# A change to a kernel

A Trainium2 kernel in Tile. Each change is traced through the code before it is run; then its result is given, and at the end why.

## The inputs

From the reference program:

~~~python
D_MODEL = 1024
BATCH = 1
SEQ = 256
DEPTH = 2
N_A_LAYERS = DEPTH // 2
N_B_LAYERS = DEPTH - N_A_LAYERS
EPS = 1e-6
PLE_DIM = 256
D_FF = ((8 * D_MODEL // 3 + 255) // 256) * 256
A_KEY_DIM = 128
A_HEADS = D_MODEL // A_KEY_DIM
A_VAL_DIM = D_MODEL // A_HEADS
A_WIDTH = A_HEADS * A_KEY_DIM
A_CHUNK = 64
B_HEADS = 16
B_NOPE = 128
B_ROPE = 64
B_VDIM = 128
B_Q_LORA = 512
B_KV_LORA = 256
Q_BLOCK = 128
ROPE_THETA = 10000.0
HEAD_DIM = 64
MOBA_HEADS = D_MODEL // (2 * HEAD_DIM)
NSA_HEADS = D_MODEL // (2 * HEAD_DIM)
NSA_KV_GROUPS = 2
NSA_HPG = NSA_HEADS // NSA_KV_GROUPS
MOBA_BLOCK = 256
MOBA_TOPK = 3
CMP_LEN = 32
CMP_STRIDE = 16
SLC_BLOCK = 64
SLC_TOPN = 16
WINDOW = 512
Q_CHUNK = 128
RMS_EPS = 1e-6
NEG = -1e9
FORCE_BONUS = 1e4
MOBA_W = MOBA_HEADS * HEAD_DIM
NSA_W = NSA_HEADS * HEAD_DIM
KV_W = NSA_KV_GROUPS * HEAD_DIM
SPLITS = [MOBA_W] * 4 + [NSA_W] + [KV_W] * 6 + [3 * NSA_HEADS] + [NSA_W]
D_IN = sum(SPLITS)
_drawn_inputs = setup_inputs
def setup_inputs(seed=0):
    out = dict(first_inputs(seed))
    for name, value in second_inputs(seed + 1).items():
        if name != "x":
            out[name + "_2"] = value
    return out
def setup_inputs(seed=0):
    import zlib
    import numpy as np
    out = dict(_drawn_inputs(seed))
    spreads = {}
    factors = {'a_out_gain': 4.461,
     'kv_norm_in': 8.0,
     'kv_latent_norm': 8.0,
     'b_q_norm': 8.0,
     'b_ada_2': 2.849,
     'pe_k_2': 8.0}
    for name, (base, spread) in spreads.items():
        noise = np.random.default_rng([zlib.crc32(name.encode()), seed]).standard_normal(out[name].shape)
        drawn = base * np.exp(spread * noise) if base else spread * noise
        out[name] = __import__('jax').numpy.asarray(drawn.astype(out[name].dtype))
    for name, factor in factors.items():
        out[name] = (out[name] * factor).astype(out[name].dtype)
    return out
~~~

## The kernel

This version passes the check below. Parts that the changes do not touch are left out, as marked.

~~~python
import math
from contextlib import ExitStack, contextmanager
import numpy as np
import concourse.bass as bass
import concourse.tile as tile
from concourse import bass_isa
from concourse import mybir
from concourse._compat import with_exitstack
F32 = mybir.dt.float32
F32R = mybir.dt.float32r
BF = mybir.dt.bfloat16
I32 = mybir.dt.int32
AF = mybir.ActivationFunctionType
OP = mybir.AluOpType
AX = mybir.AxisListType
D = 1024
FF = 2816
EPS = 1e-6
BIG = 2.0 ** 100
NEGM = -1e30
LAG = 1
AHEAD = 2
HPT = 60
INV_FREQ = [
    1065353216, 1061157137, 1058010522, 1054337179, 1050798235, 1047712803, 1043732615, 1040747895,
    1036831949, 1033475085, 1030116802, 1026341397, 1023510243, 1019364175, 1016180025, 1012562930,
    1008981770, 1005959600, 1001931932, 998911607, 995049016, 991652109, 988353832, 984533390,
    981668463, 977573004, 974350870, 970790693, 967166816, 964208661, 960132947, 957076594]
C_DIST, C_DISTC, C_OKC, C_INVF, C_SGN, C_ID, C_MASK, C_COLS = (
    0, 384, 414, 416, 417, 418, 546, 1314)
def constants():
    c = np.zeros((128, C_COLS), np.float32)
    p = np.arange(128)
    c[:, C_ID:C_ID + 128] = np.eye(128)
    s, t = p[:, None], p[None, :]
    for i, m in enumerate((1, 2, 4, 8, 16)):
        c[:, C_MASK + 128 * i:C_MASK + 128 * (i + 1)] = (
            (s // (2 * m) == t // (2 * m)) & (s % (2 * m) < m) & (t % (2 * m) >= m))
    c[:, C_MASK + 640:C_MASK + 768] = s == t
    for m in (32, 64):
        c[:, C_MASK + 512:C_MASK + 640] += (
            (s // (2 * m) == t // (2 * m)) & (s % (2 * m) < m) & (t % (2 * m) >= m))
    q, k = p[:, None], p[None, :]
    c[:, C_DIST:C_DIST + 128] = c[:, C_DIST + 256:C_DIST + 384] = np.where(q >= k, q - k, BIG)
    c[:, C_DIST + 128:C_DIST + 256] = q + 128 - k
    for a in range(2):
        tt = a * 128 + p
        d = tt[:, None] - (16 * np.arange(15)[None, :] + 31)
        c[:, C_DISTC + 15 * a:C_DISTC + 15 * a + 15] = np.where(d >= 0, d, BIG)
        c[:, C_OKC + a] = tt >= 31
    c[:, C_INVF] = np.array(INV_FREQ, np.uint32).view(np.float32)[p % 32]
    c[:, C_SGN] = np.where(p % 64 < 32, -1.0, 1.0)
    return c
class Step:
    __slots__ = ("load", "tok", "joint", "first", "grp")
    def __init__(self, load, tok, joint, first, grp):
        self.load, self.tok, self.joint, self.first, self.grp = load, tok, joint, first, grp
class Builder:
    def __init__(self, ctx, tc, a, stop=None):
        self.tc, self.nc, self.a, self.stop = tc, tc.nc, a, stop
        pool = lambda n, b, **k: ctx.enter_context(tc.tile_pool(name=n, bufs=b, **k))
        self.const = pool("const", 1)
        self.rawp = pool("raw", 3)
        self.whip = pool("whi", 7)
        self.wlop = pool("wlo", 7)
        self.t4p = pool("t4", 15)
        self.t2p = pool("t2", 5)
        self.h32p = pool("h32", 2)
        self.junkp = pool("junk", 1)
        self.t1p = pool("t1", 3)
        self.pp = pool("P", 4)
        self.ptp = pool("PT", 2)
        self.biasp = pool("bias", 2)
# ... lines 74 to 82 left out
    def psum(self, acc, att):
        if self.banks:
            self.banks.close()
        self.banks, self.split_banks = ExitStack(), att > 2
        self.accp, self.attp, self.trp = [
            self.banks.enter_context(self.tc.tile_pool(name=n, bufs=b, space=bass.MemoryType.PSUM))
            for n, b in (("acc", acc), ("att", att), ("tr", 8 - acc - att))]
    def t4(self, dt=F32, name="t4"):
        return self.t4p.tile([128, 1024], dt, name=name, tag="t4")
    def t4v(self, k, dt=F32, name="t4"):
        return self.t4(dt, name).rearrange("p (k n) -> p k n", k=k)
    def t4hl(self, name):
        return [self.t4v(4, F32R, name) for _ in range(2)]
    def t2(self, dt=F32, name="t2"):
        return self.t2p.tile([128, 512], dt, name=name, tag="t2")
# ... lines 98 to 103 left out
    def acc(self, t=0):
        if t and self.split_banks:
            return self.att()
        return self.accp.tile([128, 512], F32, name="acc", tag="acc")
    def att(self):
        return self.attp.tile([128, 512], F32, name="att", tag="att")
    def tr(self):
        return self.trp.tile([128, 512], F32, name="tr", tag="tr")
    def unit(self, parts, nk, n, order=None, spare=False, pool=False):
        nc = self.nc
        raw = self.rawp.tile([128, 2048], F32, name="raw", tag="raw")[:, :nk * n].rearrange("p (k n) -> p k n", k=nk)
# ... lines 115 to 121 left out
        for k in range(0, nk, per):
            m = min(per, nk - k)
            hl = [p.tile([128, 1024], F32R, name=g, tag=g)[:, :m * n].rearrange("p (k n) -> p k n", k=m)
                  for p, g in (((self.t4p, "t4"),) * 2 if spare else ((self.whip, "whi"), (self.wlop, "wlo")))]
            for src, dst in order or [(lambda r: r,) * 2]:
                x = src(raw[:, k:k + m])
                nc.scalar.copy(out=dst(hl[0]), in_=x)
# ... lines 129 to 137 left out
    def mm3(self, out, l, r, first, last):
        for i, (x, y) in enumerate(((0, 0), (0, 1), (1, 0))):
            self.nc.tensor.matmul(out, lhsT=l[x], rhs=r[y], start=first and i == 0, stop=last and i == 2)
    def mm(self, out, l, r, start=True, stop=True):
        self.nc.tensor.matmul(out, lhsT=l, rhs=r, start=start, stop=stop)
    def add(self, load=None, tok=None, joint=None, first=None):
        self.steps.append(Step(load, tok, joint, first, self.grp))
    @contextmanager
    def group(self, on=True):
        self.ngrp += 1
        keep, self.grp = self.grp, self.ngrp if on else self.grp
        yield
        self.grp = keep
# ... lines 151 to 156 left out
    def event(self):
        due = [d for d in self.dq if d[0] <= 0]
        self.dq = [[d[0] - 1, d[1]] for d in self.dq if d[0] > 0]
        for _, fn in due:
            fn()
    def weave(self, main, extra):
        keep, self.steps = self.steps, []
        main()
        ms, self.steps = self.steps, []
        extra()
        es, n = self.steps, len(ms) - 4
        self.steps = keep
        k = 0
        for i, m in enumerate(ms):
# ... lines 171 to 215 left out
    def setup(self):
        nc, a, const = self.nc, self.a, self.const
        self.idt = const.tile([128, 128], F32, name="idt")
        nc.scalar.dma_start(out=self.idt, in_=a["consts"][:, C_ID:C_ID + 128])
# ... lines 220 to 231 left out
    def setup_rest(self):
        nc, a = self.nc, self.a
        self.C = self.const.tile([128, C_ID], F32, name="C")
        nc.scalar.dma_start(out=self.C, in_=a["consts"][:, :C_ID])
# ... lines 236 to 248 left out
        ps = self.tr()[:, :o]
# ... lines 250 to 255 left out
    def stat(self, t, g, ss):
        junk = self.junkp.tile([128, 512], BF, name="junk", tag="junk")
        self.nc.scalar.activation(out=junk, in_=self.X[t][:, g * 512:(g + 1) * 512], func=AF.Square, scale=D ** -0.5,
                                  accum_out=ss[:, g:g + 1])
    def after(self, t, g, nxt):
        nc, s, X = self.nc, slice(g * 512, (g + 1) * 512), self.X[t]
# ... lines 262 to 267 left out
        if nxt == "final":
            if t == 0 and g == 0:
                self.fn = self.t4(name="fn")
                nc.scalar.dma_start(out=self.fn, in_=self.a["final_norm"][None, :].to_broadcast([128, D]))
# ... lines 272 to 275 left out
        ms, r = self.small(1, "ms"), self.small(1, "r")
        ss = self.ss[t]
        nc.vector.tensor_scalar(out=ms, in0=ss[:, 0:1], scalar1=ss[:, 1:2], scalar2=EPS, op0=OP.add, op1=OP.add)
        nc.gpsimd.tensor_tensor(out=r, in0=ms, in1=self.half[:, :1], op=OP.pow)
        self.r[t] = f = r
        if nxt == "final":
            u, q, f = self.small(1, "u"), self.small(1, "q"), self.small(1, "rq")
            nc.vector.reciprocal(out=ms, in_=ms)
            nc.vector.tensor_scalar(out=u, in0=ss[:, 2:3], scalar1=ss[:, 3:4], scalar2=ms, op0=OP.add, op1=OP.mult)
# ... lines 285 to 288 left out
        if nxt != "plain":
            xs = self.src[t] = self.t4(name="xs")
            for h in range(2):
                hs = slice(h * 512, (h + 1) * 512)
# ... lines 293 to 295 left out
    def rsqrt(self, ss, w=1):
        nc = self.nc
        ms, r = self.small(w, "ms"), self.small(w, "rstd")
        if isinstance(ss, tuple):
            nc.vector.tensor_scalar(out=ms, in0=ss[0], scalar1=ss[1], scalar2=EPS, op0=OP.add, op1=OP.add)
        else:
            nc.vector.tensor_scalar(out=ms, in0=ss, scalar1=EPS, scalar2=None, op0=OP.add)
        nc.gpsimd.tensor_tensor(out=r, in0=ms, in1=self.half[:, :w], op=OP.pow)
        return r
    def rstd(self, src, n):
        junk, ss = self.junkp.tile([128, 512], BF, name="junk", tag="junk"), self.small(1, "ss")
        self.nc.scalar.activation(out=junk[:, :n], in_=src, func=AF.Square, scale=n ** -0.5, accum_out=ss)
        return self.rsqrt(ss)
    def put_T(self, t, src, nk, outs, shift=None):
        nc = self.nc
        for g in range(0, nk, 4):
# ... lines 312 to 315 left out
            for gains, dst in outs:
                h = self.h32p.tile([128, 512], F32, name="h32", tag="h32").rearrange("p (k n) -> p k n", k=4)[:, :m]
                if shift is None:
                    nc.vector.tensor_tensor(out=h, in0=ps[:, :m], in1=gains[:, g:g + m, None].to_broadcast([128, m, 128]),
# ... lines 320 to 327 left out
    def split(self, src, dst):
        self.nc.scalar.copy(out=dst[0], in_=src)
        self.nc.vector.tensor_tensor(out=dst[1], in0=src, in1=dst[0], op=OP.subtract)
    def norm(self, t, gains, shift=None, more=()):
        with self.tc.high_priority(offset=HPT):
# ... lines 333 to 336 left out
    def ffn(self, l, j, nxt, r=None):
# ... lines 338 to 340 left out
        S = {} if r is None else r
# ... lines 342 to 352 left out
        for c in range(6):
            n = 512 if c < 5 else 256
            nk = 1024 // n
            for k0 in range(0, 8, nk):
# ... lines 357 to 363 left out
                def tok(t, w, c=c, k0=k0, n=n, nk=nk):
                    if k0 == 0:
                        ps = [self.acc(t) for _ in range(2 * n // 512)]
                        S["ps", t] = ps, [ps[0][:, :n], ps[-1][:, -n:]]
                    banks, gu = S["ps", t]
                    for k in range(nk):
                        for g, ps in enumerate(banks):
                            self.mm3(ps, self.tsl(self.hT, k0 + k, t), self.cols(w[k], slice(g * 512, (g + 1) * 512)),
                                     k0 + k == 0, k0 + k == 7)
                    if k0 + nk == 8:
                        s, u = self.t2(name="sil"), self.t2(name="au")
                        with self.tc.high_priority(offset=60):
                            nc.scalar.activation(out=s[:, :n], in_=gu[0], func=AF.Silu, scale=S["r", t])
# ... lines 377 to 382 left out
    def residual(self, f, nxt="plain"):
        def fin(t, ps):
            X = self.X[t]
            for g in range(2):
                s = slice(g * 512, (g + 1) * 512)
# ... lines 388 to 394 left out
    def out_proj(self, nk, load, aT, fin, last=2):
        S = {}
        for kp in range(nk // 2):
            def tok(t, w, kp=kp):
                if kp == 0:
                    S[t] = [self.acc(t) for _ in range(2)]
                end = kp == nk // 2 - 1
                for g, k in ((0, 0), (0, 1), (1, 0), (1, 1)) if end else ((0, 0), (1, 0), (0, 1), (1, 1)):
                    self.mm3(S[t][g], aT(kp * 2 + k, t), self.cols(w[k], slice(g * 512, (g + 1) * 512)),
# ... lines 404 to 409 left out
            keep, self.grp = self.grp, self.ngrp if kp >= nk // 2 - last else self.grp
            self.add(lambda kp=kp: load(kp), tok)
            self.grp = keep
    def act_gemm(self, w, c0, n, fin, first=None, K=8, h=None, **how):
        S = {}
# ... lines 415 to 431 left out
    def ple(self, l, nxt):
        nc, a = self.nc, self.a
        S = {}
        gains = self.gcol("norm_gains", l * 32 + 24, 8)
        def load_in():
            S["p"] = self.t4(name="pt")[:, :512].rearrange("p (t n) -> p t n", t=2)
# ... lines 438 to 449 left out
        def tok_in(t, w):
            S["in", t] = self.t4(name="pin")
            ps = [self.acc(t) for _ in range(2)]
            for g in range(2):
                s = slice(g * 512, (g + 1) * 512)
                for k in range(2):
                    self.mm3(ps[g], [x[:, k] for x in S["pT", t]], self.cols(w[k], s), k == 0, k == 1)
                nc.scalar.copy(out=S["in", t][:, s], in_=ps[g])
        def fin(g):
            def f(t, ps):
                s = slice(g * 512, (g + 1) * 512)
                sg, y = self.t2(name="sg"), self.t2(name="y")
                nc.scalar.activation(out=sg, in_=ps, func=AF.Sigmoid, scale=S["r", t])
# ... lines 463 to 465 left out
            return f
        def first(t):
            S["r", t] = self.norm(t, gains)
        self.add(load_in, tok_in, first=first_in)
        with self.group():
            self.act_gemm(a["ple_w_gate"][l], 0, 512, fin(0), first=first)
            self.act_gemm(a["ple_w_gate"][l], 512, 512, fin(1), spare=True)
    def lower_bounds(self):
        nc = self.nc
        lb = self.lb = self.const.tile([128, 24], F32, name="lb")
        l0, l1 = self.gcol("a_lb_logits", 0, 8), self.gcol("a_lb_logits", 8, 8)
        mx = self.small(8, "mx")
        e = self.small(16, "e01")
        nc.vector.tensor_tensor(out=mx, in0=l0, in1=l1, op=OP.max)
        nc.vector.tensor_tensor(out=e[:, :8], in0=l0, in1=mx, op=OP.subtract)
        nc.vector.tensor_tensor(out=e[:, 8:], in0=l1, in1=mx, op=OP.subtract)
        nc.scalar.activation(out=e, in_=e, func=AF.Exp)
        nc.vector.tensor_tensor(out=lb[:, 16:24], in0=e[:, :8], in1=e[:, 8:], op=OP.add)
        nc.vector.reciprocal(out=lb[:, 16:24], in_=lb[:, 16:24])
        nc.vector.tensor_tensor(out=lb[:, 0:8], in0=e[:, :8], in1=lb[:, 16:24], op=OP.mult)
        nc.vector.tensor_scalar(out=lb[:, 8:16], in0=lb[:, 0:8], scalar1=-1.0, scalar2=1.0, op0=OP.mult, op1=OP.add)
    def hgrn(self):
        nc, a = self.nc, self.a
        w = a["a_w_in"][0]
        S = {"v": {}, "sg": {}, "fqk": {}, "og": {}}
        gains = self.gcol("norm_gains", 8, 8)
        def load_masks(_):
            mt = self.t4(name="masks")[:, :768]
            nc.scalar.dma_start(out=mt, in_=a["consts"][:, C_MASK:C_MASK + 768])
            S["masks"] = mt.bitcast(I32).rearrange("p (l n) -> p l n", l=6)
        def fin_v(hg):
            def f(t, ps):
                if t == 0:
                    S["v", hg] = self.t4v(2, name="v")
                nc.scalar.copy(out=S["v", hg][:, t], in_=ps)
            return f
        def fin_g(hg):
            def f(t, ps):
                if t == 0:
                    S["sg", hg] = self.t4v(2, name="sg")
                nc.scalar.activation(out=S["sg", hg][:, t], in_=ps, func=AF.Sigmoid)
            return f
        def feat(hg, h2, kind):
            def joint(wt):
                if kind == "f" and h2 == 0:
                    S["fqk"][hg] = [self.t4v(4, name=n) for n in ("F", "q", "k")]
                fqk = S["fqk"][hg]
                ps = self.acc()
                for i in range(2):
                    for k in range(8):
                        self.mm3(ps[:, i * 256:(i + 1) * 256], self.cols(wt[k], slice(i * 128, (i + 1) * 128)),
                                 [x[:, k] for x in self.hT], k == 0, k == 7)
                psv = ps.rearrange("p (h n) -> p h n", h=2)
                hs = slice(2 * h2, 2 * h2 + 2)
                if kind == "q":
                    nc.scalar.activation(out=fqk[1][:, hs], in_=psv, func=AF.Copy, scale=128.0 ** -0.5)
                    return
                nc.scalar.activation(out=fqk[0][:, hs], in_=psv, func=AF.Sigmoid)
                nc.scalar.activation(out=fqk[2][:, hs], in_=psv, func=AF.Sigmoid, scale=-1.0)
                lb = self.lb
                for i in range(2):
                    h = hg * 4 + 2 * h2 + i
                    nc.vector.tensor_scalar(out=fqk[0][:, 2 * h2 + i], in0=fqk[0][:, 2 * h2 + i],
                                            scalar1=lb[:, 8 + h:9 + h], scalar2=lb[:, h:h + 1],
                                            op0=OP.mult, op1=OP.add)
                    nc.vector.tensor_scalar(out=fqk[2][:, 2 * h2 + i], in0=fqk[2][:, 2 * h2 + i],
                                            scalar1=lb[:, 8 + h:9 + h], scalar2=None, op0=OP.mult)
            return joint
        def chain(hg):
            fqk = S["fqk"][hg]
            F, A, B = (x.rearrange("p h n -> p (h n)") for x in fqk)
            accs = [self.t2(name="sT") for _ in range(2)]
            for t in range(2):
                nc.gpsimd.memset(accs[t], 0.0)
            halves = [slice(b * 64, (b + 1) * 64) for b in range(2)]
            def scores(t):
                ps = self.att()
                for h in range(4):
                    o = h * 256 + t * 128
                    for b, r in enumerate(halves):
                        x = slice(o + b * 64, o + b * 64 + 64)
                        self.mm(ps[r, h * 128 + b * 64:h * 128 + b * 64 + 64], B[:, x], A[:, x])
                return ps
            def keep(t, ps, lev, wide=False):
                for b, r in enumerate(halves):
                    c = slice(0, 128) if wide and b == 0 else r
                    n = c.stop - c.start
                    nc.vector.copy_predicated(out=accs[t].rearrange("p (h n) -> p h n", h=4)[r, :, c],
                                              mask=S["masks"][r, lev, c][:, None, :].to_broadcast([64, 4, n]),
                                              data=ps.rearrange("p (h n) -> p h n", h=4)[r, :, c])
            for t in range(2):
                keep(t, scores(t), 5)
            nc.vector.tensor_tensor(out=A, in0=A, in1=F, op=OP.mult)
            T = F
            coarse = {}
            for lev, m in enumerate((1, 2, 4, 8, 16, 32, 64)):
                if m <= 16:
                    for t in range(2):
                        ps = scores(t)
                        if m < 16:
                            keep(t, ps, lev)
                        else:
                            coarse[t] = ps
                else:
                    for t in range(2):
                        for h in range(4):
                            for b in range(64 // m):
                                o = h * 256 + t * 128 + b * 2 * m
                                q = h * 128 + b * 2 * m
                                self.mm(coarse[t][b * 2 * m:b * 2 * m + m, q + m:q + 2 * m],
                                        B[:, o:o + m], A[:, o + m:o + 2 * m])
                        if m == 64:
                            keep(t, coarse[t], 4, True)
                Tv = T.rearrange("p (b s) -> p b s", s=2)
                nb = 1024 // (2 * m)
                Av = A.rearrange("p (b s m) -> p b s m", s=2, m=m)
                Bv = B.rearrange("p (b s m) -> p b s m", s=2, m=m)
                nc.vector.tensor_tensor(out=Av[:, :, 1], in0=Av[:, :, 1],
                                        in1=Tv[:, :, 0][:, :, None].to_broadcast([128, nb, m]), op=OP.mult)
                nc.vector.tensor_tensor(out=Bv[:, :, 0], in0=Bv[:, :, 0],
                                        in1=Tv[:, :, 1][:, :, None].to_broadcast([128, nb, m]), op=OP.mult)
                if m < 64:
                    T2 = self.t2(name="T")[:, :nb]
                    nc.vector.tensor_tensor(out=T2, in0=Tv[:, :, 0], in1=Tv[:, :, 1], op=OP.mult)
                    T = T2
            ps = self.att()
            for h in range(4):
                self.mm(ps[:, h * 128:(h + 1) * 128], B[:, h * 256:h * 256 + 128], A[:, h * 256 + 128:h * 256 + 256])
            sx = self.t2(name="sx")
            nc.scalar.copy(out=sx, in_=ps)
            S["st", hg] = accs, sx
        def outs(hg):
            accs, sx = S["st", hg]
            S["og"][hg] = self.t4hl("og")
            for t in range(2):
                ps = self.att()
                for h in range(4):
                    s = slice(h * 128, (h + 1) * 128)
                    self.mm(ps[:, s], accs[t][:, s], S["v", hg][:, t, s], True, t == 0)
                    if t:
                        self.mm(ps[:, s], sx[:, s], S["v", hg][:, 0, s], False, True)
                sq, ss, o = self.t2(name="sq"), self.small(4, "ss4"), self.t2(name="o")
                nc.scalar.activation(out=sq, in_=ps, func=AF.Square, scale=128.0 ** -0.5)
                nc.vector.tensor_reduce(out=ss, in_=sq.rearrange("p (h n) -> p h n", h=4), axis=AX.X, op=OP.add)
                r = self.rsqrt(ss, 4)
                nc.vector.tensor_tensor(out=o, in0=ps, in1=S["sg", hg][:, t], op=OP.mult)
                ov = o.rearrange("p (h n) -> p h n", h=4)
                nc.vector.tensor_tensor(out=ov, in0=ov, in1=r[:, :, None].to_broadcast([128, 4, 128]), op=OP.mult)
                self.later(lambda t=t, ov=ov: put(hg, t, ov))
        def put(hg, t, ov):
            pt = self.tr().rearrange("p (k n) -> p k n", k=4)
            for k in range(4):
                nc.tensor.transpose(pt[:, k], ov[:, k], self.idt)
            g = self.gcol("a_out_gain")
            hi, lo = [x[:, :, t * 128:(t + 1) * 128] for x in S["og"][hg]]
            nc.scalar.activation(out=hi, in_=pt, func=AF.Copy, scale=g)
# ... lines 622 to 626 left out
        for hg in range(2):
            for kind, c0 in (("f", 1024), ("q", 0)):
                for h2 in range(2):
                    self.add(lambda c=c0 + hg * 512 + h2 * 256: self.kunit(w, 0, 8, c, 256), None, feat(hg, h2, kind))
            self.add(None, None, lambda _, hg=hg: chain(hg))
            if hg == 0:
                self.add(None, None, lambda _: outs(0))
        self.act_gemm(w, 2560, 512, fin_v(1))
        self.act_gemm(w, 3584, 512, fin_g(1))
        self.add(None, None, lambda _: outs(1))
        self.out_proj(8, lambda kp: self.kunit(a["a_w_out"][0], kp * 2, 2, 0, D),
                      lambda k, t: self.tsl(S["og"][k // 4], k % 4, t), self.residual(1.0))
    def rope_tables(self):
        nc, const = self.nc, self.const
        pi = self.t2(I32, "posi")[:, :256]
        nc.scalar.dma_start(out=pi, in_=self.a["positions"].to_broadcast([128, 256]))
        ang = self.t2(name="ang")[:, :256]
# ... lines 644 to 649 left out
        for name, turn in (("cosT", 0.25), ("sinT", 0.0)):
            n, r = self.t2(name="turns")[:, :256], const.tile([128, 256], F32, name=name)
# ... lines 652 to 665 left out
    def rope(self, ps, scale, dst):
        nc = self.nc
        q, w = self.t1(name="rope0"), self.t1(name="rope1")
        nc.scalar.activation(out=q, in_=ps, func=AF.Copy, scale=scale)
        for o in (0, 32, 64, 96):
            nc.scalar.activation(out=w[o:o + 32], in_=ps[o ^ 32:(o ^ 32) + 32], func=AF.Copy, scale=scale)
# ... lines 672 to 674 left out
    def shared_kv(self):
        nc, a, const = self.nc, self.a, self.const
        S = {}
# ... lines 678 to 686 left out
        def fin(t, ps):
            c = self.t2(name="ckv")
            nc.scalar.activation(out=c[:, :320], in_=ps[:, :320], func=AF.Copy, scale=S["r", t])
            nc.scalar.copy(out=c[:, 320:384], in_=c[:, 256:320])
# ... lines 691 to 704 left out
    def exps(self, ps, bias, P, rs, more=0):
        nc = self.nc
        mx = self.small(2, "mx")
        for t, s in enumerate((slice(0, 128), slice(128, 384))):
            o = s.start + (t + 1) * more
            nc.vector.tensor_tensor_reduce(out=P[:, s], in0=ps[:, o:o + s.stop - s.start], in1=bias[:, s], scale=-1.0,
                                           scalar=3e38, op0=OP.add, op1=OP.min, accum_out=mx[:, t:t + 1])
            nc.scalar.activation(out=P[:, s], in_=P[:, s], func=AF.Exp, scale=-1.0, bias=mx[:, t:t + 1],
                                 accum_out=rs[:, t:t + 1])
    def scaled(self, P, r):
        for t, s in enumerate((slice(0, 128), slice(128, 384))):
            self.nc.vector.tensor_scalar(out=P[:, s], in0=P[:, s], scalar1=r[:, t:t + 1], scalar2=None, op0=OP.mult)
    def softmax(self, ps, bias):
        P, rs, ri = self.prob()[:, :384], self.small(2, "rs"), self.small(2, "ri")
        self.exps(ps, bias, P, rs)
# ... lines 720 to 722 left out
    def pT_of(self, P):
# ... lines 724 to 727 left out
        PT = self.ptp.tile([128, 384], F32, name="PT", tag="PT")
        nc.scalar.copy(out=PT, in_=pt)
        return PT
    def mla(self):
        nc, a = self.nc, self.a
        S = {}
        gains = self.gcol("norm_gains", 32 + 8, 8)
        cqT = [x[:, 0:4] for x in self.hT]
        def make_mask(_):
            cmask = S["mask"] = self.t4(name="cmask")[:, :384]
# ... lines 738 to 741 left out
        def fin_dq(t, ps):
            c = self.t2(name="cq")
            nc.scalar.activation(out=c, in_=ps, func=AF.Copy, scale=S["r", t])
# ... lines 745 to 747 left out
        scale = 192.0 ** -0.5
        def kv_up(g):
            def tok(t, w):
                if t == 0:
                    S["V", g] = self.t4(name="V").rearrange("p (t n) -> p t n", t=2)
# ... lines 753 to 757 left out
            def joint(w):
                KT = S["K", g] = self.t4(name="KT").rearrange("p (h n) -> p h n", h=4)
                for h2 in range(2):
                    ps = self.acc()
                    for i in range(2):
                        for k in range(2):
                            c = (2 * h2 + i) * 256
                            self.mm3(ps[:, i * 256:(i + 1) * 256], self.cols(w[k], slice(c, c + 128)),
                                     [x[:, k] for x in self.ckvT], k == 0, k == 1)
                    nc.vector.tensor_copy(out=KT[:, 2 * h2:2 * h2 + 2], in_=ps.rearrange("p (h n) -> p h n", h=2))
# ... lines 768 to 774 left out
        def q_up(g, h2):
            def joint(w):
                qT = self.t2(name="qT").rearrange("p (h n) -> p h n", h=2)
                ps = self.acc()
                for i in range(2):
                    for k in range(4):
                        self.mm3(ps[:, i * 256:(i + 1) * 256], self.cols(w[k], slice(i * 128, i * 128 + 128)),
                                 [x[:, k] for x in cqT], k == 0, k == 3)
                nc.scalar.activation(out=qT, in_=ps.rearrange("p (h n) -> p h n", h=2), func=AF.Copy, scale=scale)
                pr = self.acc()[:, :256]
                for k in range(4):
                    self.mm3(pr, self.cols(w[k], slice(256, 384)), [x[:, k] for x in cqT], k == 0, k == 3)
                qr = self.t1(name="qr")
                self.rope(pr, scale, qr)
                attend(g, h2, qT, qr)
            return joint
        def attend(g, h2, qT, qr):
            self.run_pending()
            KT, V = S["K", g], S["V", g]
            ps = [self.att()[:, :384] for _ in range(2)]
            rows = [slice(i * 64, (i + 1) * 64) for i in range(2)]
            for t, o, nk in ((0, 0, 128), (1, 128, 256)):
                s = slice(t * 128, (t + 1) * 128)
                for i in range(2):
                    self.mm(ps[i][:, o:o + nk], qT[:, i, s], KT[:, 2 * h2 + i, :nk], True, False)
                for i, r in enumerate(rows):
                    self.mm(ps[i][:, o:o + nk], qr[r, s], self.krT[r, :nk], False, True)
            PT = [self.pT_of(self.softmax(p, S["mask"])) for p in ps]
            def out():
                po = self.att().rearrange("p (h n) -> p h n", h=2)
                for i in range(2):
                    vs = slice((2 * h2 + i) * 128, (2 * h2 + i + 1) * 128)
                    self.mm(po[:, i], V[:, 0, vs], PT[i][:, 0:256], True, False)
                    self.mm(po[:, i, 128:], V[:, 1, vs], PT[i][:, 256:384], False, True)
                if h2 == 0:
                    S["o", g] = self.t4hl("oT")
                self.split(po, [x[:, 2 * h2:2 * h2 + 2] for x in S["o", g]])
# ... lines 812 to 820 left out
        for g in range(4):
            if g > 1:
                up(g)
            for h2 in range(2):
                self.add(lambda g=g, h2=h2: load_q(g * 768 + h2 * 384), None, q_up(g, h2))
        self.add(None, None, lambda _: self.run_pending())
# ... lines 827 to 832 left out
    def ada(self, l):
        nc, a = self.nc, self.a
        S = {}
        w = a["w_ada_2"][l]
        def load(c, kp):
            if c == 0 and kp == 0:
                S["acc"] = {}
            if kp == 0:
                S["acc"][c] = self.t4(name="ada")
                nc.gpsimd.memset(S["acc"][c], 0.0)
                nc.scalar.dma_start(out=S["acc"][c][0:1], in_=a["b_ada_2"][l:l + 1, c * 1024:(c + 1) * 1024])
            raw = self.rawp.tile([128, 2048], F32, name="raw", tag="raw")
# ... lines 845 to 855 left out
        def total(c):
            tot = self.t4(name="tot")
            nc.gpsimd.partition_all_reduce(tot, S["acc"][c], 128, bass_isa.ReduceOp.add)
            if c == 2:
                GP = self.t4(name="GP")
                nc.scalar.dma_start(out=GP, in_=a["g_post_2"][l:l + 1].to_broadcast([128, D]))
# ... lines 862 to 865 left out
            junk = self.t2(name="diag")
            for k in range(8):
                nc.vector.tensor_tensor_reduce(out=junk[:, :128], in0=tot[:, k * 128:(k + 1) * 128], in1=self.idt, scale=1.0,
# ... lines 869 to 872 left out
        for c in range(3):
            for kp in range(4):
                self.add(lambda c=c, kp=kp: load(c, kp), None, joint(c, kp))
            self.add(None, None, lambda _, c=c: total(c))
    def bias(self, slope):
        b = self.biasp.tile([128, 416], F32, name="bias", tag="bias")[:, :414]
# ... lines 879 to 881 left out
    def scores(self, ps, q, k, more=0):
        for t, o, nk in ((0, 0, 128 + more), (1, 128 + more, 256 + more)):
            for p, x, y in zip(ps, q, k):
                self.mm(p[:, o:o + nk], x[:, t * 128:(t + 1) * 128], y[:, :nk])
    def layer2(self, l):
        nc, a = self.nc, self.a
        w, w_out = a["w_in_2"][l], a["w_out_2"][l]
        S = {}
        fm = {}
        def first(t):
            G, sh, _ = self.mod[l]
            self.norm(t, G, sh)
        def fin_vm(t, ps):
            if t == 0:
                S["vm"] = self.t4(name="vm").rearrange("p (t n) -> p t n", t=2)
# ... lines 897 to 900 left out
        for k0, nk in ((0, 3), (3, 3), (6, 2)):
            def tok(t, wt, k0=k0, nk=nk):
# ... lines 903 to 908 left out
                if k0 == 6:
                    vv = S["v", t] = self.t2(name="vsw")
# ... lines 911 to 913 left out
            def joint(wt, k0=k0, nk=nk):
                if k0 == 0:
                    S["kk"] = [self.att() for _ in range(2)]
                for k in range(nk):
                    for i in range(2):
                        self.mm3(S["kk"][i][:, :256], self.cols(wt[k], slice(i * 256, i * 256 + 128)),
                                 [x[:, k0 + k] for x in self.hT], k0 + k == 0, k0 + k == 7)
                if k0 == 6:
                    keys = self.t4(name="keys")
                    S["keys"] = keys[:, :271], keys[:, 512:768]
                    for i in range(2):
                        nc.scalar.copy(out=S["keys"][i][:, -256:], in_=S["kk"][i][:, :256])
# ... lines 926 to 928 left out
        def two(wt):
            ps = self.acc()
            for i in range(2):
                for k in range(8):
                    self.mm3(ps[:, i * 256:(i + 1) * 256], self.cols(wt[k], slice(i * 128, (i + 1) * 128)),
# ... lines 934 to 943 left out
        def load_cmp():
            S["w1"] = []
            w2 = S["w2"] = self.miscp.tile([128, 128], F32, name="w2", tag="w2")
            for b, (n1, n2) in enumerate((("w_ck1_2", "w_ck2_2"), ("w_cv1_2", "w_cv2_2"))):
                w1 = self.t4(name="w1").rearrange("p (j n) -> p j n", j=16)
# ... lines 949 to 953 left out
        def cmp(wt):
            ps = two(wt)
            wins = []
            for b, pe in enumerate(("pe_k_2", "pe_v_2")):
                KD = self.t4(name="KD")[:, :514].rearrange("p (g n) -> p g n", g=2)
                for g in range(2):
                    src = ps[g * 64:(g + 1) * 64, b]
                    nc.scalar.copy(out=KD[0:64, g, 1:257], in_=src)
                    nc.scalar.copy(out=KD[64:128, g, 0:256], in_=src)
                kv = KD[:, :, 1:257].rearrange("p g (i j two) -> p g i j two", i=16, two=2)[:, :, :, :, 0]
                W = self.t2(name="win").rearrange("p (a j g i) -> p a j g i", a=2, j=8, g=2)
                for h in range(2):
                    for g in range(2):
                        nc.vector.tensor_tensor(
                            out=W[:, h, :, g].rearrange("p j i -> p i j"), in0=kv[:, g],
                            in1=self.gcol(pe, l * 16 + 8 * h, 8)[:, None, :].to_broadcast([128, 16, 8]), op=OP.add)
                wins.append(W)
            pp = self.tr()[:, :30]
            rows = [slice(b * 64, (b + 1) * 64) for b in range(2)]
            for j in range(16):
                for b, r in enumerate(rows):
                    h = j // 8
                    self.mm(pp[r].rearrange("p (g i) -> p g i", g=2), S["w1"][b][:, j], wins[b][:, h, j % 8, :, h:h + 15],
# ... lines 977 to 982 left out
            nc.scalar.activation(out=z, in_=z, func=AF.Tanh, scale=math.sqrt(2.0 / math.pi))
# ... lines 984 to 987 left out
            self.mm(pc[:, :30], w2[0:64], z[0:64])
            for g, r in enumerate(rows):
                nc.vector.tensor_copy(out=S["keys"][0][r, :15], in_=pc[r, g * 15:(g + 1) * 15])
            pv = self.tr()
            for g in range(2):
                self.mm(pv[:15, g * 64:(g + 1) * 64], z[64:128, g * 15:(g + 1) * 15], w2[64:128, 0:64])
# ... lines 994 to 997 left out
        def feat(name, h2, fn):
            def joint(wt):
                ps = two(wt)
                if h2 == 0:
                    fm[name] = self.t4v(4, name=name)
                fn(fm[name][:, 2 * h2:2 * h2 + 2], ps)
            return joint
        def ev_q(o, ps):
            nc.scalar.activation(out=o, in_=ps, func=AF.Copy, scale=0.125)
# ... lines 1007 to 1016 left out
        def moba(i):
# ... lines 1018 to 1020 left out
            rows = [slice(h * 64, (h + 1) * 64) for h in range(2)]
            ps = [self.att()[:, :384] for _ in rows]
            self.scores(ps, [q[r, i] for r in rows], [k[r, i] for r in rows])
            for h, r in enumerate(rows):
                PT.append(self.pT_of(self.softmax(ps[h], self.bias(2 * i + h))))
            vs = [slice((2 * i + h) * 64, (2 * i + h + 1) * 64) for h in range(2)]
            def out():
                po = self.att()[:, :256]
                for h, r in enumerate(rows):
                    self.mm(po[r], S["vm"][:, 0, vs[h]], PT[h][:, 0:256], True, False)
                for h, r in enumerate(rows):
                    self.mm(po[r, 128:], S["vm"][:, 1, vs[h]], PT[h][:, 256:384], False, True)
                put_y(i, po, fm["zm"][:, i])
            self.pending = out
        def nsa(i):
# ... lines 1036 to 1038 left out
            rows = [slice(g * 64, (g + 1) * 64) for g in range(2)]
            bias = [self.bias(4 * g + i) for g in range(2)]
            rs, ri = [[self.small(6, n) for _ in rows] for n in ("rs6", "ri6")]
            Ps = [[self.prob() for _ in range(2)] for _ in rows]
            Pcs = [P[0][:, 384:414].rearrange("p (t n) -> p t n", t=2) for P in Ps]
            for b in range(2):
                ps = [self.att() for _ in rows]
                more = 15 * (b == 0)
                self.scores(ps, [q[r, i] for r in rows], [S["keys"][b][r] for r in rows], more)
                if b == 0:
                    for g in range(2):
                        mx = self.small(2, "mxc")
                        for t in range(2):
                            nc.vector.tensor_tensor_reduce(out=Pcs[g][:, t], in0=ps[g][:, 143 * t:143 * t + 15],
                                                           in1=bias[g][:, 384 + 15 * t:399 + 15 * t], scale=-1.0,
                                                           scalar=3e38, op0=OP.add, op1=OP.min, accum_out=mx[:, t:t + 1])
                            nc.scalar.activation(out=Pcs[g][:, t], in_=Pcs[g][:, t], func=AF.Exp, scale=-1.0,
                                                 bias=mx[:, t:t + 1], accum_out=rs[g][:, 4 + t:5 + t])
                for g in range(2):
                    self.exps(ps[g], bias[g], Ps[g][b], rs[g][:, 2 * b:2 * b + 2], more)
            for g in range(2):
# ... lines 1060 to 1068 left out
                nc.vector.tensor_tensor(out=Pcs[g], in0=Pcs[g], in1=ri[g][:, 4:6, None].to_broadcast([128, 2, 15]),
# ... lines 1070 to 1075 left out
            PTc = self.t2(name="PTc").rearrange("p (g n) -> p g n", g=2)[:15]
            nc.scalar.copy(out=PTc, in_=pt)
            def out():
                po = self.att()[:, :256]
                for b in range(2):
                    vs = [slice(b * 152 + g * 64, b * 152 + (g + 1) * 64) for g in range(2)]
                    for g, r in enumerate(rows):
                        self.mm(po[r], S["v", 0][:, vs[g]], PT[b][g][:, 0:256], b == 0, False)
                    for g, r in enumerate(rows):
                        self.mm(po[r, 128:], S["v", 1][:, vs[g]], PT[b][g][:, 256:384], False, False)
                for g, r in enumerate(rows):
                    self.mm(po[r], vc[:15, r], PTc[:, g], False, True)
                put_y(4 + i, po, fm["zn"][:, i])
            self.pending = out
        for h2 in range(2):
            for nm, c0, ev in (("qn", 2048, ev_q), ("zn", 3352, ev_z)):
                self.add(lambda c=c0 + h2 * 128: pair_unit(c), None, feat(nm, h2, ev))
            self.add(None, None, lambda _, h2=h2: [nsa(2 * h2 + i) for i in range(2)])
        for h2 in range(2):
            for nm, c0, ev in (("qm", 0, ev_q), ("km", 512, ev_k), ("zm", 1536, ev_z)):
                self.add(lambda c=c0 + h2 * 256: self.kunit(w, 0, 8, c, 256), None, feat(nm, h2, ev))
            self.add(None, None, lambda _, h2=h2: [moba(2 * h2 + i) for i in range(2)])
        self.add(None, None, lambda _: self.run_pending())
# ... lines 1099 to 1103 left out
                    parts.append((lambda r, g=g: r[g * 64:(g + 1) * 64], w_out[o:o + 128].rearrange("(k p) n -> p k n", p=64)))
                return self.unit(parts, 2, D)
            return self.kunit(w_out, kp * 2 - 4, 2, 0, D, spare=True)
        def fin(t, ps):
            ss, z = self.small(2, "ssy"), []
            for g in range(2):
                junk = self.junkp.tile([128, 512], BF, name="junk", tag="junk")
                nc.scalar.activation(out=junk, in_=ps[g], func=AF.Square, scale=D ** -0.5, accum_out=ss[:, g:g + 1])
                z.append(self.t2(name="z"))
                nc.vector.tensor_tensor(out=z[g], in0=ps[g], in1=self.mod[l][2][:, g * 512:(g + 1) * 512], op=OP.mult)
            r = self.rsqrt((ss[:, 0:1], ss[:, 1:2]))
            for g in range(2):
                X = self.X[t][:, g * 512:(g + 1) * 512]
                nc.vector.scalar_tensor_tensor(out=X, in0=z[g], scalar=r, in1=X, op0=OP.mult, op1=OP.add)
                self.after(t, g, "out" if l else "pre")
        self.out_proj(8, load_out, lambda k, t: self.tsl(S["y", 1 - k // 4], k % 4, t), fin, 4)
@with_exitstack
def kernel_body(ctx, tc, a, out, stop=None):
    b = Builder(ctx, tc, a, stop)
    b.out = out
    nc = tc.nc
    def done(name):
        if stop != name:
            return False
        b.flush()
        for t in range(2 if stop != "b1" else 0):
            nc.sync.dma_start(out=out[0, t * 128:(t + 1) * 128], in_=b.X[t])
        return True
    late = lambda f: (lambda: b.add(None, None, lambda _: f()))
    b.weave(lambda: b.ffn(0, 0, "pre"), lambda: [late(f)() for f in (b.setup_rest, b.lower_bounds)])
    if done("ffn00"):
        return
    b.hgrn()
    if done("mix0"):
        return
    b.weave(lambda: b.ffn(0, 1, "plain"), late(b.rope_tables))
    if done("ffn01"):
        return
    b.ple(0, "plain")
    if done("ple0"):
        return
    r = b.shared_kv()
    b.add(None, None, lambda _: b.ada_start())
    b.weave(lambda: b.ffn(1, 0, "plain", r), lambda: b.ada(0))
    if done("ffn10"):
        return
    b.mla()
    if done("mix1"):
        return
    b.weave(lambda: b.ffn(1, 1, "plain"), lambda: b.ada(1))
    b.ple(1, "final")
    if done("ple1"):
        return
    b.flush()
    b.psum(3, 3)
    b.layer2(0)
    if done("b0"):
        return
    b.layer2(1)
    b.flush()
_INS = ['x', 'p', 'positions', 'norm_gains', 'ffn_w_in', 'ffn_w_out', 'ple_w_gate', 'ple_w_in', 'a_w_in',
        'a_lb_logits', 'a_out_gain', 'a_w_out', 'kv_norm_in', 'kv_w_down', 'kv_latent_norm', 'kv_w_up', 'b_w_dq',
        'b_q_norm', 'b_w_uq', 'b_w_out', 'final_norm', 'c_2', 'w_ada_2', 'b_ada_2', 'g_pre_2', 'g_post_2', 'w_in_2',
        'w_out_2', 'pe_k_2', 'pe_v_2', 'w_ck1_2', 'w_ck2_2', 'w_cv1_2', 'w_cv2_2']
def kernel(**inputs):
    import concourse.bacc as bacc
    from concourse.bass_utils import run_bass_kernel_spmd
    nc = bacc.Bacc("TRN2", target_bir_lowering=False, num_devices=1)
    arrays, a = {}, {}
    for name in _INS:
        arrays[f"in_{name}_dram"] = np.ascontiguousarray(inputs[name])
    arrays["in_consts_dram"] = constants()
    for name, v in arrays.items():
        a[name[3:-5]] = nc.dram_tensor(name, v.shape, mybir.dt.from_np(v.dtype), kind="ExternalInput").ap()
    out = nc.dram_tensor("out_0_dram", (1, 256, D), F32, kind="ExternalOutput").ap()
    with tile.TileContext(nc) as tc:
        kernel_body(tc, a, out)
    r = run_bass_kernel_spmd(nc, [arrays], core_ids=[0])
    return r.results[0]["out_0_dram"]
~~~

## The check

Each version is built for the chip and then run in the instruction-level simulator with its race detector on. The run must end, and the outputs must be finite and agree with the reference within bounds. A version can fail by a data race, a semaphore race, a deadlock, NaN or inf, wrong values, a read of memory that it has not written, or a refusal by the build. The simulator fills memory that was never written with NaN and refuses most reads of bytes that still belong to an earlier tile. Tile gives a tile its slot at its first write; tiles of one tag take their slots in the order in which the code first writes them, while other ready work may be reordered; a deadlock over slots is found when the kernel is built.

## Change 1, to the kernel above

~~~diff
--- before.py
+++ after.py
@@ -1129,6 +1129,7 @@
         for t in range(2 if stop != "b1" else 0):
             nc.sync.dma_start(out=out[0, t * 128:(t + 1) * 128], in_=b.X[t])
         return True
+    man = tc.manual_schedule(engines={mybir.EngineType.PE}); man.__enter__()
     late = lambda f: (lambda: b.add(None, None, lambda _: f()))
     b.weave(lambda: b.ffn(0, 0, "pre"), lambda: [late(f)() for f in (b.setup_rest, b.lower_bounds)])
     if done("ffn00"):
@@ -1161,6 +1162,7 @@
         return
     b.layer2(1)
     b.flush()
+    man.__exit__(None, None, None)
 _INS = ['x', 'p', 'positions', 'norm_gains', 'ffn_w_in', 'ffn_w_out', 'ple_w_gate', 'ple_w_in', 'a_w_in',
         'a_lb_logits', 'a_out_gain', 'a_w_out', 'kv_norm_in', 'kv_w_down', 'kv_latent_norm', 'kv_w_up', 'b_w_dq',
         'b_q_norm', 'b_w_uq', 'b_w_out', 'final_norm', 'c_2', 'w_ada_2', 'b_ada_2', 'g_pre_2', 'g_post_2', 'w_in_2',
~~~

### Trace

1. Hunk one, in `kernel_body` after `done`: `man = tc.manual_schedule(engines={mybir.EngineType.PE}); man.__enter__()` opens a mode for the TensorE queue only, before the first `b.weave`. Hunk two: `man.__exit__(None, None, None)` after `b.layer2(1)` and `b.flush()`. No tile, tag, shape, bank, index or operand is altered. What is touched is the order of TensorE instructions: matmuls and transposes would be issued in the order the code writes them, and priorities no longer move them.

2. Which instructions does the span cover? Everything from `ffn(0, 0)` to the last flush. `Builder(ctx, tc, a, stop)` runs before it, so any transposes made in its constructor stay outside. The early `return` lines under `done(...)` would skip the exit, but `kernel` calls `kernel_body(tc, a, out)` with `stop` None, so `stop != name` holds each time and `__exit__` is reached.

3. Does fixing the TensorE order remove a semaphore? Tile derives RAW, WAR and WAW dependencies from tile accesses and emits waits for them. The name restricts scheduling, and no printed line takes dependency tracking away, in contrast with `tile_critical`. Whether the method also alters waits is not printed. Nothing visible supports a race.

4. Can written order on TensorE form a cycle with slots? For a cycle, a matmul must stand before another TensorE instruction whose result it needs, or need a slot whose release depends on a later TensorE instruction. The first kind cannot arise: a program written in sequence has every producer before its consumer. The second kind needs the code to write a tile of a tag while every slot of that tag is held by tiles with later readers.

5. PSUM counts by hand for the second kind. After `b.psum(3, 3)` there are acc 3, att 3, tr 2, eight banks. In `layer2`, `S["kk"]` takes two att slots at k0 == 0, held until the copies at k0 == 6. `split_banks` is `att > 2`, true, so `acc(t=1)` also returns an att tile. That is at most two plus one, three slots, should the token-1 accumulator be an att tile and persist; the allocation in `tok` is left out. Three fit.

6. `nsa`: each b takes two att tiles, then `out` takes one as pending. At b == 1 two more are first written; the b == 0 pair is read by `exps` through VectorE `tensor_tensor_reduce`, written before b == 1's scores. The third slot serves one tile at once; the second waits on VectorE work whose inputs are earlier TensorE outputs. No wait points to a later matmul.

7. `hgrn` `chain`: at m == 16, `coarse[0]` and `coarse[1]` hold two att tiles through m == 64, then `keep(..., 4, True)` releases each. The next `ps = self.att()` follows both. `scores` for m < 16 rotate with their `keep` written immediately after. With two att slots, m == 16's pair waits only for the m == 8 keeps. In that phase the exact bank count sits in left-out lines, but order is unchanged by the diff.

8. Deferred work: `self.later` and `event` run `put` later in emission. That is trace-time Python, so the transposes `nc.tensor.transpose(pt[:, k], ov[:, k], self.idt)` are written after `o` is produced. `weave` likewise interleaves steps while emitting. Thus the written order is already the software-pipelined one.

9. Could SBUF slots form a cycle with TensorE fixed? Tiles of one tag are first written in code order already. A t4 slot waits for its earlier tile's last reader, often a matmul. A cycle needs that matmul to be written after some matmul depending on the new tile. If the old tile's last reader came later in the code than the new tile's consumer, an unrestricted scheduler could hoist that reader; fixed order could not. Example: `attend` calls `self.run_pending()` first, so the former `out` reads PT (two slots) before the new `pT_of` pair is written. In `nsa`, four `prob` tiles match `pp` with 4 slots; its `run_pending` place is left out. The printed cases need no hoist.

10. Accumulation: `mm3(ps[:, i * 256:...], ..., k == 0, k == 7)` opens i == 0 and ends it before i == 1 in one bank. In `joint` each `kk[i]` has its own bank. In `coarse`, all matmuls carry start and touch other columns after reads of nothing pending. Written order keeps every start before its accumulators, and in-bank `first_mm` clears bits, not data, per the Trainium skill's PSUM page. `self.mm(po[:, i, 128:], ..., False, True)` follows its start matmul.

11. Weighing: values cannot alter through reordering under tracked dependencies. The riskiest point is a slot cycle that needed hoisting, first met at build; the printed pipelined order, with `run_pending()` before reuse, closes the visible cases. An unknown refusal by the method is a smaller risk. The forecast is a pass, probably slower or faster only.

Verdict before the run: it passes the check (chance of passing: 77 in 100).

### Result

The version deadlocked.

~~~text
DeadlockException: Deadlock detected!
Tile raw_10970 (needed by I-10971, InstDMACopy from kernel.py::116) is waiting for a slot of tag 'raw' (without tag= or offset=, a tile's tag is its name) of pool 'raw' (bufs=3); all of that tag's slots are held by raw_10544, raw_10604, raw_10909.
Tile whi_10550 (needed by I-10552, InstTensorCopy from kernel.py::128) is waiting for a slot of tag 'whi' (without tag= or offset=, a tile's tag is its name) of pool 'whi' (bufs=7); all of that tag's slots are held by whi_10124, whi_10130, whi_10190, whi_10196, whi_10486, whi_10490, whi_10546.
Tile bias_10629 (needed by I-10630, InstTensorScalarPtr from kernel.py::879) is waiting for a slot of tag 'bias' (without tag= or offset=, a tile's tag is its name) of pool 'bias' (bufs=2); all of that tag's slots are held by bias_10377, bias_10379.
Tile PT_10345 (needed by I-10346, InstTensorCopy from kernel.py::729) is waiting for a slot of tag 'PT' (without tag= or offset=, a tile's tag is its name) of pool 'PT' (bufs=2); all of that tag's slots are held by PT_10333, PT_10339.
Tile tr_10353 (needed by I-10354, InstMatmult from kernel.py::1075) is waiting for a slot of tag 'tr' (without tag= or offset=, a tile's tag is its name) of pool 'tr' (bufs=2); all of that tag's slots are held by tr_10341, tr_10347.
If the tiles on a line above must be live at the same time, raise bufs= for their tag or give some of them another tag.
  line 1181, in kernel: with tile.TileContext(nc) as tc:
~~~

## Trying a fix

`nsa` keeps four transposed tiles, `PT[b][g]`, for `out`, but pool PT has bufs=2. PT_10333 and PT_10339 hold both slots; the copy I-10346 cannot write PT_10345. Thus tr_10341 and tr_10347 stay uncopied, and I-10354 gets no tr slot. Only `out`'s matmuls free PT, and they are written after I-10354. The free scheduler could hoist the b == 0 ones; `manual_schedule` on PE forbids it. The raw, whi and bias lines likely wait behind this. A repair must give all four results room before `out`, if it keeps this written order on TensorE. Bigger `bufs` costs SBUF; each `prob` tile is likely dead after its transposes, and `pp` has 4 slots, so the transpose can return into it. `attend` and `moba` need only two.

~~~diff
--- before.py
+++ after.py
@@ -70,5 +70,4 @@
         self.t1p = pool("t1", 3)
         self.pp = pool("P", 4)
-        self.ptp = pool("PT", 2)
         self.biasp = pool("bias", 2)
         self.smallp = pool("small", 12)
@@ -726,5 +725,5 @@
         for k in range(3):
             nc.tensor.transpose(pt[:, k * 128:(k + 1) * 128], P[:, k * 128:(k + 1) * 128], self.idt)
-        PT = self.ptp.tile([128, 384], F32, name="PT", tag="PT")
+        PT = P[:, :384]
         nc.scalar.copy(out=PT, in_=pt)
         return PT
~~~

All four copies can now follow their transposes, both tr slots rotate, and I-10354 precedes `out` harmlessly. Pcs in columns 384:414 stays intact, and no space is added. P tiles now live until `out`, so `run_pending` must likely precede new ones in `nsa` and `moba`. The left-out `prob` must give F32 tiles, and no left-out line may read P afterwards. A later slot cycle that the first deadlock hid is the larger risk. Chance of passing: 77 in 100.

The patched version passed the check.

The run confirms that returning the transposes into the `prob` tiles clears the build's deadlock with TensorE order still fixed; the patched version was not run on a chip. It cures the fault and gives up early release of `P`: a new softmax tile may now wait for `out`. The try's sentence "A repair must give all four results room before `out`" is too strict if it means room outside `tr`. As to slot order alone, with three PT slots the third copy would free a `tr` slot for I-10354, and the fourth result could wait in the other until `out`'s first matmuls free PT; whether SBUF has room for a third PT slot was not counted, and it was not run. Dropping pool PT was not tested alone. That `P` is F32 and dead after its transposes, and where `run_pending` stands, were guesses at left-out lines.

## Why change 1 failed

The rule that decides the case is in the check's text: a tile gets its slot at its first write, tiles of one tag are first written in code order, and other ready work may be reordered. Before the change, that last freedom protected `nsa`: the b == 0 matmuls of `out()` could be issued ahead of the transposes written before them, and so free the PT slots. Fixing TensorE's order took it away.

On a chip. The build stops while the instructions are being ordered, so no program exists and nothing reaches a chip.

The trace in hindsight. Step 9 asked the right question, then answered it wrongly: "The printed cases need no hoist." It counted two PT tiles for `attend` and four `prob` tiles for `nsa`, but never PT in `nsa`, although the printed `out()` reads `PT[b][g]` for two b and two g. The lines that allocate the transposes' PSUM tiles are left out, but the message shows that they use tag `tr`. Two PT plus two `tr` slots hold exactly those four transpose results; the printed `nc.scalar.copy(out=PTc, in_=pt)` needs a fifth before `out()`. That arithmetic shows that a hoist was needed.

Step 9's test was also too narrow: "A cycle needs that matmul to be written after some matmul depending on the new tile" looks at one tag. Here the TensorE instruction in front is held up over a slot of `tr`, and the wait reaches PT only through the copies that would empty the `tr` slots. The patched version takes PT out of that chain: its four results go into `prob` tiles, whose 4 slots step 9 had already counted.

Step 6 walked only the att tiles of `nsa`. Step 8's "the written order is already the software-pipelined one" was used in step 11 as if it showed slot safety; it does not. Step 11's claim that this order "closes the visible cases" is false, since `nsa` is a visible case that stays open.

Step 10 is also false in part: the `coarse` matmuls at m == 32 rewrite columns that the m == 16 `scores` matmuls had written, not other columns. That does not bear on this failure.

To carry over. When a change fixes TensorE's order to the written one, count for each tag the tiles whose release waits, directly or through other engines and slots (here `tr` into PT), for a later-written TensorE instruction. If a TensorE instruction before that one needs a tile more than the slots hold, the kernel depended on the scheduler moving the later one forward.
